# A change to a kernel

A Trainium2 kernel in raw Bass. Each change is traced through the code before it is run; then its result is given, and at the end why.

## The inputs

From the reference program:

~~~python
D_MODEL = 1024
BATCH = 1
SEQ = 256
DEPTH = 2
CHUNK = 64
Q_BLOCK = 128
NORM_EPS = 1e-6
RWKV_HEADS = 8
RWKV_HEAD_DIM = 64
RWKV_WIDTH = RWKV_HEADS * RWKV_HEAD_DIM
DECAY_LORA = 64
ICLR_LORA = 64
GATE_LORA = 128
DECAY_SCALE = math.exp(-0.5)
LNX_EPS = 64e-5
MLA_HEADS = 8
Q_LORA = 384
KV_LORA = 256
QK_NOPE = 64
QK_ROPE = 32
V_HEAD = 64
ROPE_THETA = 10000.0
D_FF = 2816
N_EXPERTS = 8
TOP_K = 2
D_FF_EXPERT = 3584
N_DENSE = (DEPTH + 1) // 2
N_MOE = DEPTH // 2
SHIFT_SIZES = (RWKV_WIDTH, RWKV_WIDTH, RWKV_WIDTH, DECAY_LORA, ICLR_LORA, GATE_LORA)
REST_SIZES = (Q_LORA, KV_LORA, QK_ROPE, D_MODEL, D_MODEL)
SHIFT_WIDTH = sum(SHIFT_SIZES)
IN_WIDTH = SHIFT_WIDTH + sum(REST_SIZES)
HEAD_DIM = 64
A_HEADS = 8
IDX_HEADS = 4
IDX_DIM = 64
TOPK_MAX = 256
B_HEADS = 4
B_VDIM = 2 * HEAD_DIM
D_A = A_HEADS * HEAD_DIM
D_B = B_HEADS * B_VDIM
FFN_HIDDEN = -(-8 * D_MODEL // (3 * 256)) * 256
EPS = 1e-6
DENSE_Q_BLOCK = 128
SPARSE_Q_BLOCK = 32
POS_OFFSET_MAX = 4096
def setup_inputs(seed=0):
    out = dict(first_inputs(seed))
    for name, value in second_inputs(seed + 1).items():
        if name != "x":
            out[name + "_2"] = value
    return out
def setup_inputs(seed=0):
    import zlib
    import numpy as np
    out = dict(_drawn_inputs(seed))
    spreads = {}
    factors = {'a0': 3.275,
     'k_k': 4.222,
     'lnx_g': 3.534,
     'lnx_b': 4.752,
     'q_norm': 7.506,
     'kv_norm': 3.501,
     'router_b': 3.096,
     'a_q_norm_2': 8.0,
     'a_k_norm_2': 8.0,
     'idx_k_norm_2': 3.684,
     'b_q_norm_2': 4.416,
     'b_k_norm_2': 4.991,
     'b_subln_2': 3.488}
    for name, (base, spread) in spreads.items():
        noise = np.random.default_rng([zlib.crc32(name.encode()), seed]).standard_normal(out[name].shape)
        drawn = base * np.exp(spread * noise) if base else spread * noise
        out[name] = __import__('jax').numpy.asarray(drawn.astype(out[name].dtype))
    for name, factor in factors.items():
        out[name] = (out[name] * factor).astype(out[name].dtype)
    return out
~~~

## The kernel

This version passes the check below. Parts that the changes do not touch are left out, as marked.

~~~python
import math
from contextlib import ExitStack
import numpy as np
import concourse.bass as bass
import concourse.mybir as mybir
F32 = mybir.dt.float32
I32 = mybir.dt.int32
ALU = mybir.AluOpType
ACT = mybir.ActivationFunctionType
AX = mybir.AxisListType
P = 128
T = 256
TT = T // P
D = 1024
KD = D // P
CHUNK = 64
NCH = T // CHUNK
HEADS = 8
RJ = 4
EPS = 1e-6
LNX_EPS = 64e-5
DECAY = math.exp(-0.5)
SHIFT_M = 14
SHIFT_W = SHIFT_M * P
FF = 2816
FF_E = 3584
EXPERTS = 8
FW = 256
SLOTS = 6
NB = 4
MLA_SCALE = 96 ** -0.5
HEAD_SCALE = 64 ** -0.5
K_SEL = 64
NEG = -1.0e30
GONE = -3.0e38
HELD = [4, 3, 2, 2, 1, 1, 1, 1]
NJ = 6
STRIP = 32
NS = NJ * P // STRIP
SPARE, PAIR = 6, 7
STATIC = [(r, m) for r, n in enumerate(HELD) for m in range(n)]
STRIPS = [(None, j) if c == 0 else STATIC[3 * j + c - 1] if 3 * j + c - 1 < len(STATIC) else
          ((None, PAIR), (None, PAIR), (None, SPARE))[3 * j + c - 1 - len(STATIC)]
          for j in range(NJ) for c in range(4)]
COPIED = [s for s, (r, q) in enumerate(STRIPS) if r is None and q >= SPARE]
SLOTS_E = NS * STRIP
NSTAT, NDYN = len(STATIC), NS - len(STATIC)
LATE = NS * STRIP - 3 * STRIP
FE = 512
# ... lines 50 to 55 stand in the diff
UNSEL = 1024.0
TWO_PI = 2 * math.pi
TWO_PI_HI = 6.28125
ROUND = 1.5 * 2 ** 23
CONST = {}
_at = 0
for _n, _w in [("ident", P), ("freq", 2), ("eps", 3), ("pick_q", 12), ("blk", P), ("eye", 64), ("strict", 64), ("incl", 64), ("lvl0t", 64), ("lvl", 6 * 64),
               ("rot96", 96), ("mla", 384), ("causal", 384), ("reset", T),
               ("tri", P), ("index", EXPERTS), ("row", STRIP), ("held", EXPERTS), ("held_rows", EXPERTS), ("steps", EXPERTS),
               ("nth_row", EXPERTS), ("strip_at", NSTAT), ("again", TT * EXPERTS)]:
    CONST[_n] = (_at, _w)
    _at += _w
NCONST = _at
NEAR = CONST["blk"][0]
MOD_NOW = 8
MODS_EARLY, MODS_SPREAD = 4, 30
def mods_after(piece):
    return mods_until(piece) - mods_until(piece - 1) if piece >= 1 else 0
def mods_ahead(q):
    return (0, 1, 2, 1)[q]
def mods_until(piece):
    return MODS_EARLY + (24 - MODS_EARLY) * min(piece, MODS_SPREAD) // MODS_SPREAD
V1 = {}
_at = 0
for _n, _w in [("ada_b0", 24), ("ada_b1", 24), ("norm_mix", 8), ("norm_ffn", 8), ("tshift_mu", 14), ("w0", 4),
               ("a0", 4), ("k_k", 4), ("k_a", 4), ("r_k", 4), ("lnx_g", 4), ("lnx_b", 4), ("q_norm", 3),
               ("kv_norm", 2), ("c", 8), ("norm_final", 8)]:
    V1[_n] = _at
    _at += _w
V2 = {}
_at = 0
for _n, _w in [("attn_norm", 8), ("ffn_norm", 8), ("gate_bias", 16), ("a_q_norm", 1), ("a_k_norm", 1),
               ("idx_k_norm", 1), ("b_q_norm", 1), ("b_k_norm", 1), ("b_subln", 1), ("diff_lambda", 4)]:
    V2[_n] = _at
    _at += _w
V2_ROWS = _at
B1_PIECES = [(256 * i, 256, [(0, P, 2 * i), (P, P, 2 * i + 1)]) for i in (6, 2, 3, 0, 1, 4, 5)]
B1_REST = [(1792, 256, [(0, P, 14), (P, P, 15)]), (2048, 256, [(0, P, 16), (P, P, 17)]),
           (2304, 160, [(0, P, 18), (64, 96, 19)])] + \
    [(2464 + 256 * i, 256, [(0, P, 20 + 2 * i), (P, P, 21 + 2 * i)]) for i in range(8)]
FILL_OPS, FILL_HALF, FILL_LEVEL = "RR", ("R", "RR"), ("MR", "MR", "MR", "MR", "M")
FILL_CHUNK, FILL_END = ("R", "RM", "RM"), "R"
LATE_MODS, LATE_LEVELS = 12, 5
FILL_ALL = FILL_OPS + "".join(FILL_HALF) + "".join(FILL_LEVEL) + 4 * "".join(FILL_CHUNK) + FILL_END
YA_AT = [[m] for m in range(8)]
GATES_AT = {"B": [[0, 1], [2, 3], [4], [5, 6], [7]], "A": [[8], [9], [10], [11], [12], [13], [14], [15], []]}
B2_PIECES = [(1536, 256, 8), (1792, 68, "idx")] + [(1860 + 256 * i, 256, 11 + 2 * i) for i in range(4)] + \
    [(256 * i, 256, 2 * i) for i in range(4)] + [(at, 256, "nat") for at in (1024, 1280, 2884, 3140)] + \
    [(3396 + 256 * i, 256, "gate") for i in range(8)]
QK_TILES = 19
HN_GROUPS = [(8, 3), (11, 4), (15, 4), (0, 4), (4, 4)]
N_VEC_FIRST, N_VEC = 16, 62
LAM_INIT = [0.8 - 0.6 * math.exp(-0.3 * l) for l in range(2)]
def constants():
    k = np.zeros((P, NCONST), np.float32)
    def put(name, a, rows=slice(0, P)):
        at, w = CONST[name]
        k[rows, at:at + w] = a
    i, j = np.arange(P)[:, None], np.arange(P)[None, :]
    put("ident", i == j)
    put("blk", i // 64 == j // 64)
    ci, cj = i % 64, np.arange(64)[None, :]
    put("eye", ci == cj)
    put("strict", ci < cj)
# ... lines 120 to 150 left out
    put("strip_at", np.array([STRIP * m for _, m in STATIC], np.float32)[None, :] + 0 * i)
# ... lines 152 to 163 left out
        self.before, self.per = list(self.done), per
# ... lines 165 to 168 left out
def build(nc, A, out):
    ctx = ExitStack()
    with ctx:
# ... lines 172 to 215 left out
        wide_loaded = [sem(f"wide_loaded{i}") for i in range(WIDE)]
        wide_used = [sem(f"wide_used{i}") for i in range(WIDE)]
# ... lines 218 to 329 left out
        RK4 = [chunk_heads(9), chunk_heads(10)]
        AT, RT, BT, KT = (tiles(i, 4) for i in (12, 13, 14, 15))
        Bn, Kn, Vn = (slot4(i).rearrange("p (a n) -> p a n", a=TT) for i in (16, 17, 18))
        bon = tiles(19, 4)
        yT, ysq = tiles(14, 4), tiles(15, 4)
        sq = h
        MV = sh[:, 0:4, :].rearrange("p (a b) t -> p a (b t)", a=TT)
        U = sh[:, 4:8, :].rearrange("p (a b) t -> p a (b t)", a=TT)
        sqk, rsk, sqa, rsy = tiles(16, 4), tiles(17, 4), tiles(0, 5), tiles(18, 4)
        rs = tiles(2, 8)
        mrg1 = tiles(12, 8)
        qraw, qsin, qrot, krot = tiles(0, 8), tiles(2, 8), tiles(4, 8), tiles(6, 8)
        mvn = slot4(8).rearrange("p (a n) -> p a n", a=TT)
        sm1, pb1, pT1 = (slot4(i)[:, 0:768].rearrange("p (b n) -> p b n", b=2) for i in (9, 10, 1))
        oT1 = tiles(15, 4)
        tmp1 = tiles(16, 4)
        kpe = tiles(17, 4)
        FT = FF // P
        hidden = tiles(0, FT)
        hidden_sums = W4[:, FT * T:2 * FT * T]
        h_sums = W4[:, 2 * FT * T:2 * FT * T + 2048].rearrange("p (i k t) -> p i k t", i=4, t=P)
        sums_at = 2 * FT * T + 2048
        weight_sums = [W4[:, sums_at + 2048 * b:sums_at + 2048 * (b + 1)] for b in range(2)]
        parts_at = sums_at + 4096
        parts = [W4[:, parts_at + 1024 * b:parts_at + 1024 * (b + 1)].rearrange("p (i t) -> p i t", t=P) for b in range(3)]
        DOWN_PARTS = [(0, 4), (8, 4), (16, 3)]
        UP_UNITS, DOWN_UNITS = 2 * (FF // FW - 1), D // FW
        UNIT_PIECES = UP_UNITS + DOWN_UNITS * len(DOWN_PARTS)
        def hidden_sums_of(j):
            k0, half = DOWN_PARTS[j]
            return hidden_sums[:, k0 * T:k0 * T + 4 * half * P].rearrange("p (i k t) -> p i k t", i=4, t=P)
        def halves_of_tokens(src, half):
            lo, hi = src[:, 0:half, :], src[:, half:2 * half, :]
            return lo[:, :, 0:P], lo[:, :, P:T], hi[:, :, 0:P], hi[:, :, P:T]
        def weight_sums_of(n, half):
            return weight_sums[n % 2][:, 0:4 * half * P].rearrange("p (i k t) -> p i k t", i=4, t=P)
        def unit_of_piece(n):
            if n < UP_UNITS:
                return n, 0, True
            unit, part = divmod(n - UP_UNITS, len(DOWN_PARTS))
            return UP_UNITS + unit, part, part == len(DOWN_PARTS) - 1
        weights_at, mod_at_slot, late_at_slot = {}, {}, {}
        late_part = [up[:, i // 2, i % 2 * T:i % 2 * T + T] for i in range(4)]
        hgT = W4[:, 0:KD * SLOTS_E].rearrange("p (k s) -> p k s", k=KD)
        y_at = KD * SLOTS_E
        wide_at = y_at + NJ * D
        wide = [ring[:, 2 * i:2 * i + 2, :].rearrange("p a n -> p (a n)") for i in range(3)] + \
            [W4[:, wide_at + 4096 * i:wide_at + 4096 * (i + 1)] for i in range(2)]
        h_nat = sg[:, 0:8, :].rearrange("p (a k) t -> p a (k t)", a=TT)
        pick_in = sh[:, 0:6, :].rearrange("p j t -> p (j t)").rearrange("p (a s) -> p a s", a=TT)
        pick_out = sh[:, 6:12, :]
        def static_slots(ap):
            return ap.rearrange("p (j i) -> p j i", i=P)[:, 0:NSTAT // 3, STRIP:P]
        def first_slots(ap):
            return ap.rearrange("p (j i) -> p j i", i=P)[:, :, 0:STRIP]
        hid_e = sg[:, 0:12, :].rearrange("p (j b) t -> p j (b t)", j=NJ)
        copies = [sg[:, 12:16, :].rearrange("p (b m) t -> p b (m t)", b=2), up]
        def hidT(j, lo, hi):
            return h[:, 2 * j:2 * j + 2, :].rearrange("p m t -> p (m t)")[:, lo:hi] if j < 4 else \
                qa[:, 2 * j - 8:2 * j - 6, :].rearrange("p m t -> p (m t)")[:, lo:hi]
        scratch, scratch_at = sg[:, 8:12, :].rearrange("p j t -> p (j t)"), [0]
        def words(n):
            at = scratch_at[0]
            scratch_at[0] += n
# ... lines 394 to 402 stand in the diff
                row = i * FE + k // 2 * P
                return [(to % WIDE, A["moe_w2"][0, bass.ds(expert, 1), row:row + P, col:col + WAYS])
                        for to, col in ((n - 1, 0), (n, WAYS))]
            w = A["moe_w1" if kind == "g" else "moe_w3"]
            return [(n % WIDE, w[0, bass.ds(expert, 1), k * P:(k + 1) * P, i * FE:(i + 1) * FE])]
        def y_of(j):
            return W4[:, y_at + j * D:y_at + (j + 1) * D]
        AREA_OF = [6, 7, 0, 1, 2, 3]
        qk, qkr = tiles(0, 20), tiles(5, 20)
        avn, bvn = (slot4(i).rearrange("p (a n) -> p a n", a=TT) for i in (10, 11))
        sq2, rs2, rtmp = sh[:, 0:4, :], sh[:, 4:8, :], sh[:, 8:12, :]
        rl = W4[:, 12 * 1024:12 * 1024 + 1536].rearrange("p (h n) -> p h n", h=4)
        sc, wk, gt, eq = (W4[:, 14 * 1024 + i * 384:14 * 1024 + (i + 1) * 384] for i in range(4))
        selm = W4[:, 14 * 1024 + 1536:14 * 1024 + 1920]
        cs_ = W4[:, 13 * 1024 + 512:13 * 1024 + 896]
        sm2, pT2 = (slot4(i)[:, 0:768].rearrange("p (b n) -> p b n", b=2) for i in (16, 17))
        pb2 = W4[:, 0:1536].rearrange("p (b n) -> p b n", b=4)
        oA2, oB2 = tiles(18, 4), tiles(19, 4)
        mrg2, tmp2 = tiles(12, 8), tiles(14, 4)
        xg, sqg = tiles(18, 8), sg[:, 0:8, :]
        picked, placed, unpicked = words(16), words(16), words(16)
        keys, ranks, ids, key_of, left, most, more, need = (words(8) for _ in range(8))
        upto, before, base, nth_at, nth_rank = (words(8) for _ in range(5))
        ahead, expert_of, taken, nth, keyed = (table(EXPERTS, EXPERTS) for _ in range(5))
        spread = words(TT * EXPERTS * EXPERTS).rearrange("p (a r e) -> p a r e", a=TT, e=EXPERTS)
        spread_dyn = words(TT * NDYN * EXPERTS).rearrange("p (a r e) -> p a r e", a=TT, e=EXPERTS)
        dyn_of, dyn_at = table(NDYN, EXPERTS), words(NDYN)
        by_rank, weight_of = table(TT, EXPERTS), table(TT, EXPERTS)
        in_static, in_dyn = table(TT, NSTAT), table(TT, NDYN)
        weight_static, weight_dyn, total = table(TT, NSTAT), table(TT, NDYN), words(TT)
        tied, nth_tied, certain = words(16), words(16), words(2)
        assert scratch_at[0] <= 1024
        logit_parts = sg[:, 12, :]
        router = dict(lg=lambda a: small[:, 32 + 8 * a:40 + 8 * a], m8=lambda a: small[:, 48 + 8 * a:56 + 8 * a],
                      e=lambda a: small[:, 64 + 8 * a:72 + 8 * a], comb=lambda a: small[:, 104 + 8 * a:112 + 8 * a],
                      sel=lambda a: picked[:, 8 * a:8 * a + 8], pos=lambda a: placed[:, 8 * a:8 * a + 8])
        def attention_plan(tag):
            if tag[0] == "mla":
                return sm1, pb1, pT1, oT1, c("mla"), MLA_SCALE, 8, 1
            if tag[0] == "A":
                return sm2, pb2, pT2, oA2, selm, HEAD_SCALE, 8, 1
            return sm2, pb2, pT2, oB2, c("causal"), HEAD_SCALE, 4, 2
        block = ctx.enter_context(nc.Block())
        @block.tensor
        def _(pe):
            reg, count, next_of, read_out, full, stepped = counts_of("pe")
            banks, beside, slots = Turns(NB), ([3], [0] * 4), Turns(SLOTS)
            release, wide_release = [], []
            def mm(o, lhsT, rhs, start=True, stop=True, last=False, skip=False):
                ins = nc.tensor.matmul(o, lhsT, rhs, start=start, stop=stop, skip_group_check=skip)
                if wide_release and not last:
                    ins.then_inc(wide_used[wide_release.pop(0)], 1)
                elif release and not last:
                    ins.then_inc(ring_used[release.pop(0)], 1)
                return ins
            def take(key):
                b, k, per = used_banks[key] = banks.next()
                if k or per:
                    pe.wait_ge(drained[b], count(k, per))
                return bank[b], filled[b]
            def take_beside(key, among=range(4)):
                at, used = beside
                b = at[0] = among[(among.index(at[0]) + 1) % len(among)] if at[0] in among else among[0]
                k = used[b]
# ... lines 467 to 493 left out
            def sumsq(tag, groups, src=sq, take=take):
                pe.wait_ge(squared, next_of("squared"))
                for g, js in enumerate(groups):
                    t, f = take(tag + (g,))
                    contract(t[:, 0:T], len(js), lambda k: ones[:, :], lambda k: src[:, js[k], :]).then_inc(f, 1)
            def sums(tag, mat, n, src, take=take):
                for g in range(0, n, 2):
                    w = min(2, n - g)
                    t, f = take(tag + (g // 2,))
                    mm(t[:, 0:w * T], mat, src[:, g:g + w, :], last=True).then_inc(f, 1)
# ... lines 504 to 519 left out
            def attention(tag, q_of, k_of, v_of, rows, take_scores, beside=None, first=None):
                sm, pb, pT, oT, mask, scale, n, comps = attention_plan(tag)
                def scores(us):
                    ts = [take_scores(tag + ("s", u)) for u in us]
                    for (t, _), u in zip(ts, us):
# ... lines 525 to 583 left out
            def column_sums(t, k, src, by, final=False):
                for a in range(TT):
                    ins = mm(t[:, a:a + 1], src[:, k, a * P:(a + 1) * P], by, False, final, last=final, skip=True)
# ... lines 587 to 641 left out
            def project_tile(tag, kt, src, at, held):
# ... lines 643 to 647 left out
                contract(t[:, 0:T], kt, lambda k: w(k, m * P, m * P + P), lambda k: src[:, k, :]).then_inc(f, 1)
                if m == 16 // kt - 1:
                    release.append(s)
            def project(tag, kt, src, pair=None, parts=None, mods=0):
                def part(at, k):
                    if parts and at == 0:
                        pe.wait_ge(parts, next_of("merged"))
                    return src[:, k, :]
# ... lines 656 to 698 left out
            def seven_products(key, parts_of, unit, behind=None):
                (a, full_a), (b, full_b) = take_at(key + ("a",), 2 * (unit % 4)), (None, None)
                for part, (n, half, src, sums, ready) in enumerate(parts_of):
# ... lines 702 to 706 left out
                    B11, B12, B21, B22 = halves_of_tokens(src, half)
# ... lines 708 to 731 left out
            def hand_mods(n):
                for _ in range(n):
                    s, k, _ = slots.next()
# ... lines 735 to 778 left out
            def experts(norm):
# ... lines 780 to 821 left out
                def weights(n, s):
                    w = wide[n % WIDE]
# ... lines 824 to 829 left out
                for n, (kind, i, k) in enumerate(PIECES):
# ... lines 831 to 836 left out
                    pe.wait_ge(wide_loaded[n % WIDE], (n // WIDE + 1) * 16 * EXPERTS)
                    for j in range(NJ):
                        key = ("e" + kind, i, j) if kind != "d" else ("ed", i, k, j)
                        if first:
                            if kind == "d" and k == 0:
                                if i == CHUNKS_E - 1:
# ... lines 843 to 856 left out
                    wide_release.append(n % WIDE)
# ... lines 858 to 866 left out
                for j in range(NJ):
                    pe.wait_ge(*read_out(("ed", CHUNKS_E - 1, 6, j)))
                for m in range(KD):
                    if m == 4:
                        for j in range(NJ):
                            pe.wait_ge(*read_out(("ed", CHUNKS_E - 1, 7, j)))
# ... lines 873 to 912 left out
            for l in range(2):
# ... lines 914 to 926 left out
                def fill(text):
                    for what in text:
                        if what == "R":
                            rest_tile()
                        elif not l and mods_at[0] < LATE_MODS:
                            s, k, _ = slots.next()
# ... lines 933 to 958 left out
                for _, n, ms in B1_PIECES:
# ... lines 960 to 984 left out
                def turned(name, src, a):
                    t, f = take((name, l, a))
                    for j in range(RJ):
                        ins = nc.tensor.transpose(t[:, j * P:(j + 1) * P], src[:, j, a * P:(a + 1) * P], ident)
# ... lines 989 to 1180 left out
            for l in range(2):
# ... lines 1182 to 1223 left out
                for _, n, kind in B2_PIECES:
# ... lines 1225 to 1290 left out
        def _(act):
# ... lines 1292 to 1310 left out
            def root_of_logs(keys, buf):
                for key, _ in keys:
                    act.wait_ge(*read_out(key))
                at = sum(w for _, w in keys)
# ... lines 1315 to 1395 left out
            def fast_ffn(key, squares, mods=False):
# ... lines 1397 to 1402 left out
                for n in range(UP_UNITS + DOWN_UNITS):
                    unit, to = key + ("unit", n), parts[n % 3]
# ... lines 1405 to 1412 left out
                    fn(to[:, 7, :], psum_of(unit + ("a",))[:, 0:P], ACT.Copy).then_inc(first_copied, one("first_copied"))
# ... lines 1414 to 1417 left out
                    if n < UP_UNITS and n % 2 == 0:
                        act.wait_ge(*read_out(unit + ("b",)))
                        fn(to[:, 0:4, :], to[:, 0:4, :], ACT.Silu).then_inc(silu_ready, 1)
# ... lines 1421 to 1439 left out
            for l in range(2):
# ... lines 1441 to 1483 left out
                for i, m in enumerate([at for _, _, ms in B1_PIECES for _, _, at in ms]):
# ... lines 1485 to 1553 left out
                    if ch == 1:
                        act.wait_ge(*read_out(("in", l, 18)))
                        fn(sqa[:, :, :], qa[:, 0:5, :], ACT.Square).then_inc(squared, one("squared"))
                    drain_rest(1)
                    if ch == 1:
                        root([(("qa", l, 0), 1)], rs, 384)
                        root([(("qa", l, 1), 1)], rs[:, 1:2, :], 256)
                drain_rest(1)
                for hd in range(4):
                    act.wait_ge(*full(("q", l, hd)))
                    nc.scalar.activation(qraw[0:96, hd, :], psum_of(("q", l, hd))[0:96, 0:T], ACT.Copy
                                         ).then_inc(reader_of(("q", l, hd)), 1)
                act.wait_ge(*read_out(("ymean", l, 1)))
                fn(ysq[:, :, :], yT[:, :, :], ACT.Square).then_inc(squared, one("squared"))
                for hd in range(4, 8):
                    act.wait_ge(*full(("q", l, hd)))
                    nc.scalar.activation(qraw[0:96, hd, :], psum_of(("q", l, hd))[0:96, 0:T], ACT.Copy
                                         ).then_inc(reader_of(("q", l, hd)), 1)
                    if hd == 7:
                        if l == 0:
                            mod_copy(0, 1)
                        root_by_log([(("yvar", l, 0), 2), (("yvar", l, 1), 2)], rsy, 64, 1)
                for hd in range(8):
                    half = slice(64 * (hd % 2), 64 * (hd % 2) + 64)
                    act.wait_ge(*full(("kn_", l, hd // 2)))
                    ins = nc.scalar.activation(krot[0:64, hd, :], psum_of(("kn_", l, hd // 2))[half, 0:T], ACT.Copy)
                    if hd % 2:
                        ins.then_inc(reader_of(("kn_", l, hd // 2)), 1)
                def latent_values(hd):
                    if hd < TT:
                        act.wait_ge(*full(("vn_", l, hd)))
                        nc.scalar.activation(mvn[:, hd, :], psum_of(("vn_", l, hd))[:, 0:512], ACT.Copy
                                             ).then_inc(reader_of(("vn_", l, hd)), 1)
                attention(("mla", l), latent_values)
                if l == 0:
                    scale_mods(0, 3)
                projected_squares("wo", l, (lambda: scale_mods(3, MODS_EARLY)) if l == 0 else None)
                column_roots(("n2", l, 0), 0)
                shift_h(mod[:, 0:8])
                if l == 0:
                    fast_ffn(("ffn", 0), True, True)
                else:
                    act.wait_ge(*full(("logit_parts",)))
                    fn(logit_parts, psum_of(("logit_parts",))[:, 0:T], ACT.Identity, bias=rt[:, KD * STRIP:KD * STRIP + 1]
                       ).then_inc(reader_of(("logit_parts",)), 1)
                    for a in range(TT):
                        for g in range(2):
                            act.wait_ge(*full(("hnat", a, g)))
                            fn(h_nat[:, a, g * 512:(g + 1) * 512], psum_of(("hnat", a, g))[:, 0:512], ACT.Copy
                               ).then_inc(reader_of(("hnat", a, g)), 1)
                    act.wait_ge(logits_ready, next_of("logits_ready"))
                    for a in range(TT):
                        ins = fn(router["e"](a), router["lg"](a), ACT.Exp, bias=small[:, 24 + a:25 + a])
                    ins.then_inc(router_exp, one("router_exp"))
                    act.wait_ge(*full(("lam",)))
                    nc.scalar.activation(small[:, 4:8], psum_of(("lam",))[:, 0:4], ACT.Exp
                                         ).then_inc(reader_of(("lam",)), 1)
                    act.wait_ge(ids_ready, 1)
                    expert = []
                    def load_behind(p):
                        n = p + WIDE
                        if n >= len(PIECES):
                            return
# ... lines 1617 to 1630 stand in the diff
                        act.wait_ge(*full(("static", k)))
                        fn(static_slots(hgT[:, k, :]), psum_of(("static", k))[:, 0:NSTAT * STRIP].rearrange(
                            "p (j i) -> p j i", i=3 * STRIP), ACT.Copy).then_inc(reader_of(("static", k)), 1)
                    for k in range(KD):
                        t = psum_of(("dynamic", k))
                        act.wait_ge(*full(("dynamic", k)))
                        fn(first_slots(hgT[:, k, :]), t[:, 0:NJ * STRIP].rearrange("p (j i) -> p j i", i=STRIP), ACT.Copy)
                        fn(hgT[:, k, LATE:], t[:, NJ * STRIP:NDYN * STRIP], ACT.Copy).then_inc(reader_of(("dynamic", k)), 1)
                        if k:
                            load_behind(k - 1)
                    act.wait_ge(weighted, next_of("weighted"))
                    def copy_hidden(i, j):
                        act.wait_ge(*full(("eht", i, j)))
                        fn(hidT(j, 0, FE), psum_of(("eht", i, j)), ACT.Copy).then_inc(reader_of(("eht", i, j)), 1)
                    for p, (kind, i, k) in enumerate(PIECES):
                        if kind == "g" and k == KD - 1:
                            for j in range(NJ):
                                act.wait_ge(*full(("eg", i, j)))
                                fn(hid_e[:, j, :], psum_of(("eg", i, j)), ACT.Silu).then_inc(reader_of(("eg", i, j)), 1)
# ... lines 1650 to 1657 stand in the diff
                        if kind == "g" and i == 2 and k == KD - 1:
                            for q in range(3):
# ... lines 1660 to 1665 stand in the diff
                square_pair(p)
                fn(sqg[:, 2 * p:2 * p + 2, :], xg[:, 2 * p:2 * p + 2, :], ACT.Square).then_inc(x_squared, one("x_squared"))
            for k in (6, 7):
                act.wait_ge(x_ready, next_of("x_ready"))
                fn(sq[:, k, :], x[:, k, :], ACT.Square).then_inc(x_squared, one("x_squared"))
                fn(sqg[:, k, :], xg[:, k, :], ACT.Square).then_inc(x_squared, one("x_squared"))
            column_roots(("m1", 0, 0), 0, 2)
            column_roots(("nf", 0), 4)
            for l in range(2):
                if l:
                    column_roots(("m1", l, 0), 0)
                def head_squares(i):
                    g, n = HN_GROUPS[i]
                    fn(sq2[:, 0:n, :], qk[:, g:g + n, :], ACT.Square).then_inc(squared, one("squared"))
                def head_roots(i):
                    g, n = HN_GROUPS[i]
                    if i:
                        act.wait_ge(headscaled, len(HN_GROUPS) * l + i)
                    root_by_log([(("hn", l, g, j), min(2, n - 2 * j)) for j in range((n + 1) // 2)], rs2, 64, 0)
                def between(u):
                    if u == 2:
                        act.wait_ge(*read_out(("tr", l, 10)))
                        head_squares(0)
                    elif u == 5:
                        head_roots(0)
                    elif u == 8:
                        act.wait_ge(*read_out(("tr", l, 14)))
                        head_squares(1)
                    elif u == 9:
                        head_roots(1)
                    elif u == 11:
                        for hd in range(4):
                            act.wait_ge(*full(("idx", l, hd)))
                            nc.scalar.activation(rl[:, hd, :], psum_of(("idx", l, hd))[:, 0:384], ACT.Relu, scale=HEAD_SCALE
                                                 ).then_inc(reader_of(("idx", l, hd)), 1)
                    elif u == 12:
                        act.wait_ge(*read_out(("tr", l, 18)))
                        head_squares(2)
                    elif u == 13:
                        head_roots(2)
                    elif u == 16:
                        act.wait_ge(*read_out(("tr", l, 3)))
                        head_squares(3)
                    elif u == 18:
                        head_roots(3)
                    elif u == 20:
                        act.wait_ge(*read_out(("tr", l, 7)))
                        head_squares(4)
                    elif u == 22:
                        head_roots(4)
                def gate_copies(tag, hd):
                    for m in GATES_AT[tag][hd + 1]:
                        act.wait_ge(*full(("gt", l, m)))
                        fn(sg[:, m, :], psum_of(("gt", l, m))[:, 0:T], ACT.Identity, bias=col2(l, "gate_bias", m)
                           ).then_inc(reader_of(("gt", l, m)), 1)
                def beside_b(hd):
                    if hd != 1:
                        gate_copies("B", hd - 2 if hd else -1)
                def beside_a(hd):
                    if hd != 1:
                        gate_copies("A", hd - 2 if hd else -1)
                    if hd == 3:
                        root_by_log([(("yb2", l, 0), 2), (("yb2", l, 1), 2)], rs2, P, 0)
                    elif hd == 9:
# ... lines 1730 to 1735 left out
                for _, n, kind in B2_PIECES:
# ... lines 1737 to 1787 left out
        def _(dve):
# ... lines 1789 to 1931 left out
            def token_sums(dst, src, half):
                B11, B12, B21, B22 = halves_of_tokens(src, half)
# ... lines 1934 to 1958 left out
            def add_half(n, width):
                s, _ = mod_at_slot[n]
# ... lines 1961 to 1964 left out
                to = ring[:, s, 0:width] if width > 256 else mod_part[n]
                ins = tt(to, ring[:, s, 0:width], ring[:, s, width:2 * width], ADD)
# ... lines 1967 to 1971 left out
            def fast_ffn(key, add_to_x, mods=False):
                loaded = {}
                def weights(n):
                    _, part, _ = unit_of_piece(n)
# ... lines 1976 to 1988 left out
                def middle_sums(n):
                    A11, A12, A21, A22, S, _, _ = weights(n)
# ... lines 1991 to 1994 left out
                def last_sum(n):
                    A11, A12, A21, A22, S, _, _ = weights(n)
                    dve.wait_ge(dve_step, loaded[n])
                    tt(S[:, 3], A12, S[:, 1], SUB).then_inc(weight_sums_ready, one("weight_sums_ready"))
                def from_first_bank(u):
                    unit, to = key + ("unit", u), parts[u % 3]
                    bank_a = psum_of(unit + ("a",)).rearrange("p (i t) -> p i t", t=P)
                    dve.wait_ge(first_copied, next_of("first_copied"))
                    tt(to[:, 0:6:5, :], to[:, 7:8, :].to_broadcast([P, 2, P]), bank_a[:, 1:3, :], ADD).then_inc(dve_step, 1)
                    dve.wait_ge(dve_step, stepped())
                    tt(to[:, 4, :], to[:, 5, :], bank_a[:, 3, :], ADD).then_inc(reader_of(unit + ("a",)), 1)
                def seventh_product(u):
                    unit, to = key + ("unit", u), parts[u % 3]
# ... lines 2008 to 2010 left out
                    tt(to[:, 3:7:3, :], to[:, 4:6, :], bank_b[:, 0:P].unsqueeze(1).to_broadcast([P, 2, P]), ADD).then_inc(dve_step, 1)
                    loaded["seventh"] = stepped()
                def other_quarters(u):
                    unit, to = key + ("unit", u), parts[u % 3]
                    dve.wait_ge(dve_step, loaded["seventh"])
                    tt(to[:, 1:3, :], to[:, 4:7:2, :], psum_of(unit + ("b",))[:, P:3 * P].rearrange("p (i t) -> p i t", t=P),
                       ADD).then_inc(reader_of(unit + ("b",)), 1)
                def gated(u):
                    _, k, _ = gates.next()
# ... lines 2020 to 2041 left out
                for m in range(2):
                    dve.wait_ge(*full(key + (0, m)))
                    _, k, _ = gates.next()
# ... lines 2045 to 2047 left out
                for n in range(UNIT_PIECES):
                    u, _, final = unit_of_piece(n)
# ... lines 2050 to 2095 left out
            def to_static(dst, src):
                at = 0
                for r, n in enumerate(HELD):
                    if n > 1:
                        V.tensor_copy(dst[:, :, at:at + n], src[:, :, r:r + 1].to_broadcast([P, TT, n]))
                        at += n
                V.tensor_copy(dst[:, :, at:NSTAT], src[:, :, EXPERTS - (NSTAT - at):EXPERTS])
# ... lines 2103 to 2650 left out
        def _(sp_):
            reg, count, next_of, read_out, full, stepped = counts_of("sp")
            slots, wide_until = Turns(SLOTS), {}
            def load(src, kc, n):
                s, k, per = slots.next()
                if k or per:
                    sp_.wait_ge(ring_used[s], k + reg[0] * per if per else k)
                if s in wide_until:
                    sp_.wait_ge(wide_used[s // 2], wide_until.pop(s))
                sp_.dma_start(ring[:, s, 0:kc * n].rearrange("p (c n) -> p c n", c=kc), src).then_inc(ring_loaded[s], 16)
            def rows(w):
                return w.rearrange("(c p) n -> p c n", p=P)
            def matrix(w, kt, mods=0):
                n = 2048 // kt
                for q in range(D // n):
                    if mods:
                        next_modulation(mods_ahead(q))
                    load(rows(w)[:, :, q * n:(q + 1) * n], kt, n)
            handed = [0]
            def next_modulation(n):
                for _ in range(n):
                    i, q = divmod(handed[0], 12)
                    modulation(1, i, q, q + 1)
                    handed[0] += 1
            def modulation(l, i, first=0, last=12):
                for q in range(first, last):
                    load(rows(A["ada_w"][l, i])[:, :, q * 256:(q + 1) * 256], 8, 256)
            def fast_ffn(w1, w3, w2, mods=False):
                def begin_mods(piece_):
                    if mods and mods_after(piece_):
                        next_modulation(mods_after(piece_))
                for q in range(FF // FW):
                    for half, w in enumerate((w1, w3)):
                        load(rows(w)[:, :, q * FW:(q + 1) * FW], KD, FW)
                        begin_mods(2 * q + half)
                for g in range(DOWN_UNITS):
                    for j, (k0, half) in enumerate(DOWN_PARTS):
                        load(rows(w2)[:, k0:k0 + 2 * half, g * FW:(g + 1) * FW], 2 * half, FW)
                        begin_mods(2 + UP_UNITS + g * len(DOWN_PARTS) + j)
            for l in range(2):
                if l == 0:
                    modulation(0, 0, 0, MOD_NOW)
                for i, (at, n, _) in enumerate(B1_PIECES):
                    if l == 0 and i == 3:
                        modulation(0, 0, MOD_NOW)
                    load(rows(A["w_in"][l])[:, :, at:at + n], 8, n)
                tile, mods = 0, 0
                for what in FILL_ALL:
                    if what == "R":
                        if tile % 2 == 0:
                            at, n, _ = B1_REST[tile // 2]
                            load(rows(A["w_in"][l])[:, :, at:at + n], 8, n)
                        tile += 1
                    elif not l and mods < LATE_MODS:
                        modulation(0, 1, mods, mods + 1)
                        mods += 1
                for half in range(2):
                    load(rows(A["w_qb"][l])[:, :, half * 384:half * 384 + 384], 3, 384)
                load(rows(A["w_kvb"][l]), 2, 1024)
                matrix(A["rwkv_out"][l], 4)
                matrix(A["mla_out"][l], 4)
                matrix(A["w_o"][l], 8, 0 if l else MODS_EARLY)
                if l == 0:
                    fast_ffn(A["ffn_w1"][0], A["ffn_w3"][0], A["ffn_w2"][0], True)
                else:
                    sp_.wait_ge(ids_ready, next_of("ids_ready"))
                    def number(r):
# ... lines 2718 to 2727 stand in the diff
                        elif n >= WIDE:
# ... lines 2729 to 2735 stand in the diff
                    for half in range(SLOTS):
                        wide_until[half] = -(-(len(PIECES) - half // 2) // WIDE)
            for l in range(2):
                for at, n, kind in B2_PIECES:
                    load(rows(A["w_in_2"][l])[:, :, at:at + n], 8, n)
                matrix(A["w_up_b_2"][l], 4)
                matrix(A["w_up_a_2"][l], 4)
                matrix(A["w_out_2"][l], 8)
                w = A["w_ffn_in_2"][l]
                fast_ffn(w[:, 0:FF], w[:, FF:2 * FF], A["w_ffn_out_2"][l])
        @block.gpsimd
        def _(pool):
            def vector_in(v, row, src, n=P, col=0):
                r = src.shape[0] if len(src.shape) == 2 else 1
                pool.dma_start(vrow[row:row + r, v, col:col + n],
                               src if len(src.shape) == 2 else src.unsqueeze(0)
                               ).then_inc(vectors_in if v else vectors_first, 16)
            pool.wait_ge(vectors_zeroed, 1)
            tiled = lambda a: a.rearrange("(c p) -> c p", p=P)
            for l in range(2):
                vector_in(l, V1["ada_b0"], tiled(A["ada_b"][l, 0]))
                vector_in(l, V1["ada_b1"], tiled(A["ada_b"][l, 1]))
                for name in ("norm_mix", "norm_ffn", "tshift_mu", "w0", "a0", "k_k", "k_a", "lnx_g", "lnx_b", "q_norm",
                             "kv_norm"):
                    vector_in(l, V1[name], tiled(A[name][l]))
                vector_in(l, V1["r_k"], A["r_k"][l].rearrange("(c q) n -> c (q n)", q=2))
                vector_in(l, V1["c"], tiled(A["c"][0]))
                vector_in(l, V1["norm_final"], tiled(A["norm_final"]))
            for l in range(2):
                for name in ("attn_norm", "ffn_norm", "gate_bias", "b_subln"):
                    vector_in(2, l * V2_ROWS + V2[name], tiled(A[name + "_2"][l]))
                for name in ("a_q_norm", "a_k_norm", "idx_k_norm", "b_q_norm", "b_k_norm"):
                    for col in (0, 64):
                        vector_in(2, l * V2_ROWS + V2[name], A[name + "_2"][l], 64, col)
                vector_in(2, l * V2_ROWS + V2["diff_lambda"], A["diff_lambda_2"][l], 64)
            for l in range(2):
                if l:
                    b, k, _ = used_banks["g", 0, 3]
                    pool.wait_ge(filled[b], k + 1)
                    pool.wait_ge(mod_summed, sent["mod_summed"])
                pool.dma_start(up[0:64, 0, :], A["w_up"][l]).then_inc(up_in, 16)
                pool.dma_start(up[64:128, 0, :], A["a_up"][l]).then_inc(up_in, 16)
                pool.dma_start(up[:, 1, :], A["g_up"][l]).then_inc(up_in, 16)
                if not l:
                    pool.wait_ge(router_zeroed, 1)
                    pool.dma_start(rt[:, 0:KD * STRIP].rearrange("p (c n) -> p c n", c=KD)[:, :, 0:EXPERTS],
                                   A["router_w"][0].rearrange("(c p) n -> p c n", p=P)).then_inc(router_in, 16)
                    pool.dma_start(rt[0:EXPERTS, KD * STRIP:KD * STRIP + 1], A["router_b"].rearrange("o n -> n o")
                                   ).then_inc(router_in, 16)
            pool.wait_ge(strips_known, 1)
            way = [pool.value_load(place_ids[0:1, EXPERTS + q:EXPERTS + q + 1], min_val=0, max_val=EXPERTS - 1)
                   for q in (SPARE, PAIR)]
            for n in range(len(PIECES)):
                pool.wait_ge(wide_loaded[n % WIDE], (n // WIDE + 1) * 16 * EXPERTS)
                if n > 1:
                    pool.wait_ge(wide_used[(n - 2) % WIDE], (n - 2) // WIDE + 1)
                for b in (1, 0):
                    ins = pool.tensor_copy(copies[n % 2][:, b, :], wide[n % WIDE][:, bass.ds(way[b] * WAYS, WAYS)])
                ins.then_inc(copied, 1)
            for l in range(2):
                for part, (g, n) in enumerate(HN_GROUPS):
                    pool.wait_ge(headscaled, len(HN_GROUPS) * l + part + 1)
                    for i in range(0, n, 2):
                        w = min(2, n - i)
                        for to, at in ((0, 32), (32, 0), (64, 96), (96, 64)):
                            ins = pool.tensor_copy(rtmp[to:to + 32, i:i + w, :], qk[at:at + 32, g + i:g + i + w, :])
# ... lines 2802 to 2825 left out
~~~

## The check

Each version is built for the chip and then run in the instruction-level simulator with its race detector on. The run must end, and the outputs must be finite and agree with the reference within bounds. A version can fail by a data race, a semaphore race, a deadlock, NaN or inf, wrong values, a read of memory that it has not written, or a refusal by the build. The simulator fills memory that was never written with NaN and refuses most reads of bytes that still belong to an earlier tile.

## Change 1, to the kernel above

~~~diff
--- before.py
+++ after.py
@@ -50,6 +50,7 @@
 CHUNKS_E = FF_E // FE
 WIDE = 5
 WAYS = 512
+SP_RANKS = 4
 PHASES = [("g", 0), ("u", 0)] + [(kind, i - (kind == "d")) for i in range(1, CHUNKS_E) for kind in "gdu"] + \
     [("d", CHUNKS_E - 1)]
 PIECES = [(kind, i, k) for kind, i in PHASES for k in range(KD)]
@@ -394,9 +395,6 @@
             return scratch[:, at:at + n]
         def table(r, e):
             return words(r * e).rearrange("p (r e) -> p r e", e=e)
-        def by_act(n):
-            kind, _, k = PIECES[n]
-            return n >= WIDE and (k // 2 if kind == "d" else k) % 2 == 1
         def expert_columns(n, expert):
             kind, i, k = PIECES[n]
             if kind == "d":
@@ -1617,14 +1615,12 @@
                         kind, _, k = PIECES[n]
                         if p == 0 or k == 0:
                             expert[:] = [act.value_load(place_ids[0:1, r:r + 1], min_val=0, max_val=EXPERTS - 1)
-                                         for r in range(EXPERTS)]
-                        if not by_act(n):
-                            return
+                                         for r in range(SP_RANKS, EXPERTS)]
                         act.wait_ge(wide_used[n % WIDE], n // WIDE)
                         if kind == "d" and k % 2 == 0:
                             return
-                        for r in range(EXPERTS):
-                            for to, src in expert_columns(n, expert[r]):
+                        for r in range(SP_RANKS, EXPERTS):
+                            for to, src in expert_columns(n, expert[r - SP_RANKS]):
                                 act.dma_start(wide[to][:, r * WAYS:(r + 1) * WAYS], src.rearrange("o p n -> p (o n)")
                                               ).then_inc(wide_loaded[to], 16)
                     for k in range(KD):
@@ -1650,8 +1646,6 @@
                         if kind == "d" and i == CHUNKS_E - 1 and k == 0:
                             for j in range(NJ):
                                 copy_hidden(i, j)
-                        if p >= KD - 1:
-                            load_behind(p)
                         if kind == "g" and i and k in (1, 2, 3):
                             copy_hidden(i - 1, 2 * k - 2)
                             copy_hidden(i - 1, 2 * k - 1)
@@ -1660,6 +1654,8 @@
                                 act.wait_ge(*full(("picks", q)))
                                 fn(pick_out[:, 2 * q:2 * q + 2, :], psum_of(("picks", q)).rearrange("p (j t) -> p j t", t=T),
                                    ACT.Copy).then_inc(reader_of(("picks", q)), 1)
+                        if p >= KD - 1:
+                            load_behind(p)
             table_of_roots()
             for p in range(3):
                 act.wait_ge(x_ready, next_of("x_ready"))
@@ -2718,10 +2714,8 @@
                         return sp_.value_load(place_ids[0:1, r:r + 1], min_val=0, max_val=EXPERTS - 1)
                     expert = [number(r) for r in range(EXPERTS)]
                     for n, (kind, i, k) in enumerate(PIECES):
-                        if n and k == 0:
-                            expert = [number(r) for r in range(EXPERTS)]
-                        if by_act(n):
-                            continue
+                        if n == WIDE or n and k == 0:
+                            expert = [number(r) for r in range(SP_RANKS)]
                         if n < SLOTS // 2:
                             for half in (2 * n, 2 * n + 1):
                                 sp_.wait_ge(ring_used[half], slots.done[half])
@@ -2729,7 +2723,7 @@
                             sp_.wait_ge(wide_used[n % WIDE], n // WIDE)
                         if kind == "d" and k % 2 == 0:
                             continue
-                        for r in range(EXPERTS):
+                        for r in range(EXPERTS if n < WIDE else SP_RANKS):
                             for to, src in expert_columns(n, expert[r]):
                                 sp_.dma_start(wide[to][:, r * WAYS:(r + 1) * WAYS], src.rearrange("o p n -> p (o n)")
                                               ).then_inc(wide_loaded[to], 16)
~~~

### Trace

1. The hunks in diff order.
- Constant `SP_RANKS = 4` is new.
- `by_act` is removed; it gave whole pieces to one queue.
- In `load_behind` on ACT, registers are read for ranks 4..7, the `by_act` return goes, and `wide_used` is waited on for every n. DMAs write `wide[to]` columns r*512 for r = 4..7 and increment `wide_loaded[to]`.
- In the ACT piece loop, `load_behind(p)` moves from before the `copy_hidden(i - 1, ...)` calls to after the `picks` copies.
- On SP, registers are re-read at n == 5 and at each k == 0, for ranks 0..3.
- On SP, the skip goes, and the rank range is 8 for n < 5 and otherwise 4.

2. Sizes. `CHUNKS_E` = 3584/512 = 7. PHASES are g0, u0, g1, d0, u1, g2, d1, u2, ..., g6, d5, u6, d6, which is 21 phases and 168 pieces. So g0 is 0..7, u0 8..15, g1 16..23, d0 24..31, g2 40..47, u6 152..159 and d6 160..167.

3. Is each rank loaded exactly once? For n < 5, SP loads 0..7. For n >= 5, SP loads 0..3 and ACT 4..7 at `r * WAYS`, so the columns are disjoint. ACT calls `load_behind(k - 1)` for k = 1..7, giving p = 0..6, and then p = 7..167 from the loop; n reaches 167 at p = 162 and later calls return. Each piece collects 8 increments of 16 = 128, matching `(n // WIDE + 1) * 16 * EXPERTS`.

4. Are the registers right? ACT keeps a list of four and reads `expert[r - SP_RANKS]`, indices 0..3 for ranks 4..7. At p == 0 (n = 5) the list is filled before use, and it is refilled at n = 8, 16 and so on. SP's test parses as `n == WIDE or (n and k == 0)`: at n = 5 its list shrinks to four and its range is four. Pieces 1..4 still use the list of eight. No index goes out of range.

5. Could `wide_loaded[s]` meet its count through other increments? Two queues now feed it. Take s = 0: piece 0 needs 128, all from SP. Piece 5's DMAs on either queue follow a wait for `wide_used[0] >= 1`, which PE gives after piece 0. PE's wait for 256 then needs all eight DMAs of piece 5, and piece 10 starts only after piece 5's release. Each queue makes the slot wait itself, so no early increment fills a count.

6. The d pairs. For d0, n = 24 (k = 0) waits `wide_used[4] >= 4` and returns. Then n = 25 waits `wide_used[0] >= 5` and loads slots 4 and 0. Both queues keep the even wait before skipping the load. Slot 4 cannot advance past its count in between, because PE needs the ACT and SP halves of piece 24. There is no write over live weights here. Pool also reads `wide`; whether PE waits on `copied` before a release is in left-out lines, and this change leaves that untouched.

7. The new ACT waits: `act.wait_ge(wide_used[n % WIDE], n // WIDE)` with n = p + 5 means "piece p is released". ACT is in order, so this blocks every later ACT copy. What releases a piece? PE does `wide_release.append(n % WIDE)` after the j loop, and the increment is attached only inside `mm`: `if wide_release and not last: ins.then_inc(wide_used[wide_release.pop(0)], 1)`. So release of p needs the next `mm` after piece p. The question at each p is whether that `mm` needs ACT work placed behind the wait.

8. First trips: after the copy of dynamic k, ACT waits for piece k-1. Piece k's `mm` needs `hgT` k, already copied. For k = 2 the wait is piece 1, newly added, with piece 2 loaded by SP. For k = 6 the wait is piece 5, released at the latest by piece 6, whose halves were issued at p = 1 and by SP. These close.

9. Phase g end, p = 7: the six Silu copies of `("eg", 0, j)` precede the wait, so banks drain and piece 8 can issue. At p = 17, `copy_hidden(0, 0)` and `(0, 1)` now precede the wait. At p = 47 the picks copies also precede it; formerly n = 52 was d with k = 4, so `by_act` was false and no wait stood there. These give no cycle in the printed lines.

10. Middle boundaries: from u1 (p = 39) to g2, the next `mm` is a g product on `hgT`, which needs no later ACT copy. From g2 to d1, p = 47 has `hidT` copied at k = 1, 2, 3. From d1 to u2, the products again read `hgT`. These go on.

11. The last boundary, from u6 to d6, has no g phase between. The copies stand at p = 160: `if kind == "d" and i == CHUNKS_E - 1 and k == 0: for j in range(NJ): copy_hidden(i, j)`. One iteration earlier, at p = 159, ACT runs `load_behind(159)`, n = 164, a d piece with k = 4. Before, `by_act(164)` gave 4 // 2 = 2, 2 % 2 = 0, false, and ACT returned at once. Now it waits `wide_used[4] >= 32`, since 164 = 32*5 + 4. Piece 159 is the 32nd user of slot 4 (4, 9, ..., 159), so the wait is exactly for its release.

12. What follows piece 159 on PE? Piece 160's products read `hidT` of chunk 6, which only ACT's `copy_hidden(6, j)` writes. Those copies sit behind the wait for piece 159. Before them PE must fill `("eht", 6, j)` by transposes. The one printed expert-independent transpose helper, `turned`, calls `nc.tensor.transpose` directly, not `mm`, and a direct call pops nothing from `wide_release`. If the eht transposes are written so, piece 159 is released only by piece 160's first `mm`. That `mm` waits for ACT, and ACT waits for the release. The lines that write the eht transposes are left out, so this form is not printed; a transpose through `mm` without `last` would break the cycle.

13. Did a neighbouring wait already test this? The former ACT waits were at p = 157, 158, 161 and 162 (n = 162, 163, 166, 167), around but never at 159. Piece 158 is released by piece 159's products, and 161 comes after the copies. So the passing version says nothing about 159. SP also waited at n = 164, but an SP stall there does not block the copies: piece 160 was loaded at n = 161.

14. Would the load side matter? Piece 160 is loaded at n = 161, gated by pieces 155 and 156, and ACT issued its half at p = 156. That is not the obstacle. The move of `load_behind` within an iteration does not help, because the copies are in iteration 160.

15. Weighing: counts, registers, slot reuse and the split of columns hold. The one exposed place is ACT's new wait for piece 159 ahead of the chunk 6 copies. It would be a certain cycle on every schedule if the transposes bypass `mm`, as the printed style does. The forecast is a hang near the last d phase, with doubt for the left-out lines.

Verdict before the run: it deadlocks (chance of passing: 33 in 100).

### Result

The version deadlocked.

~~~text
DeadlockException: Deadlock detected!
simulate(): machine quiescent with 7 timeline(s) still parked — deadlock:
  Core 0: PE waits for ACT, ACT waits for PE.
  Core 0: PE is stuck at I-10124 (EventSemaphore, just before kernel.py:450): drained4 (Sem124) is 30 and must be >= 31. ACT I-19859 (Activation, kernel.py:1292) would add 1, but comes 1 instruction after I-19858, where ACT is stuck; 31 more instructions would add to it.
  Core 0: ACT is stuck at I-19858 (EventSemaphore, just before kernel.py:1292): wide_used4 (Sem150) is 31 and must be >= 32. PE I-10125 (Matmult, kernel.py:450) would add 1, but comes 1 instruction after I-10124, where PE is stuck; 1 more instruction would add to it.
  Core 0: DVE is stuck at I-23809 (EventSemaphore, just before kernel.py:1789): filled6 (Sem118) is 106 and must be >= 107. PE I-10128 (Matmult, kernel.py:450) would add 1, but comes 4 instructions after I-10124, where PE is stuck; 36 more instructions would add to it.
  Core 0: SP is stuck at I-30937 (EventSemaphore, just before kernel.py:2728): wide_used4 (Sem150) is 31 and must be >= 32. PE I-10125 (Matmult, kernel.py:450) would add 1, but comes 1 instruction after I-10124, where PE is stuck; 1 more instruction would add to it.
  Core 0: PL is stuck at I-32081 (TensorCopy, kernel.py:2787): wide_used4 (Sem150) is 31 and must be >= 32. PE I-10125 (Matmult, kernel.py:450) would add 1, but comes 1 instruction after I-10124, where PE is stuck; 1 more instruction would add to it.
~~~

## Trying a fix

Steps 11 and 12 found it: ACT waits for wide_used4 >= 32, PE Matmult I-10125 would give it, and PE waits for drained4 >= 31 from ACT's I-19859, likely `copy_hidden(6, 0)`. The repair must put piece 159's wait behind those copies, yet before slot 4's next load.

~~~diff
--- before.py
+++ after.py
@@ -1647,4 +1647,5 @@
                             for j in range(NJ):
                                 copy_hidden(i, j)
+                            load_behind(p - 1)
                         if kind == "g" and i and k in (1, 2, 3):
                             copy_hidden(i - 1, 2 * k - 2)
@@ -1655,5 +1656,5 @@
                                 fn(pick_out[:, 2 * q:2 * q + 2, :], psum_of(("picks", q)).rearrange("p (j t) -> p j t", t=T),
                                    ACT.Copy).then_inc(reader_of(("picks", q)), 1)
-                        if p >= KD - 1:
+                        if p >= KD - 1 and (kind, i, k) != ("u", CHUNKS_E - 1, KD - 1):
                             load_behind(p)
             table_of_roots()
~~~

The call for n = 164 only waits, so running it after the six copies at p = 160 loses no load; n = 165 still follows it and then fills slots 4 and 0. Pieces 160 to 163 are already issued, so the later waits at p = 160 to 162 should be met. Earlier boundaries were passed in the run. The remaining risk is a race or bank dependence in left-out lines, which weighs little. Chance of passing: 88 in 100.

The patched version passed the check.

The pass confirms that the order of the chunk 6 copies and the wait for piece 159 was the fault; no chip ran the patched version. It cures the cycle and keeps the split of every piece. "The repair must put" is too strong: at n = 165 ACT waits for piece 160's release, which follows piece 159's on PE, so ACT's wait at n = 164 could also be dropped. That `copy_hidden(6, 0)` is the stuck copy follows from the printed loop: after the wait at p = 159 it is the first activation in ACT's program.

## Why change 1 failed

The rule comes from the code: an increment carried by a later `mm` must not be awaited ahead of work which that `mm` needs. Before the change, the early return on `by_act` kept this wait off ACT's queue. A chip would hang too: the semaphore waits themselves are unsatisfiable, which the Trainium skill's page "Debugging Trainium Hangs" lists as a cause of hangs.

The trace in hindsight. The forecast was right. Step 11 decided it, with the arithmetic that makes piece 159 the 32nd user of slot 4. Step 13 correctly explained why no earlier ACT wait tested piece 159. Step 12 rested on left-out lines: it guessed from `turned` that the eht transposes bypass `mm`. The result shows that the release had not been carried when PE stopped. PE was by then waiting for the bank that `copy_hidden(6, 0)` drains, so the transposes that fill `("eht", 6, 0)` did not carry it; how they are written is still not printed.

To carry over. When a wait for a slot's release is added or made unconditional on an in-order queue, find the instruction that carries the deferred release at each phase boundary, and check that nothing it waits for stands behind the new wait.
